# A change to a kernel

A Trainium2 kernel in Tile. Each change is traced through the code before it is run; then its result is given, and at the end why.

## The inputs

From the reference program:

~~~python
D_MODEL = 1024
BATCH = 1
SEQ = 1024
DEPTH = 1
D_MIX = D_MODEL
GLA_WIDTH = D_MIX // 2
S5_WIDTH = D_MIX - GLA_WIDTH
GLA_HEADS = 4
GLA_DV = GLA_WIDTH // GLA_HEADS
GLA_DK = GLA_DV // 2
GLA_LOWRANK = 16
GLA_TAU = 16.0
GLA_CHUNK = 64
S5_CH = 16
S5_GROUPS = S5_WIDTH // S5_CH
S5_STATE = 64
DT_MIN = 1e-3
DT_MAX = 1e-1
N_EXPERTS = 32
TOP_K = 4
D_FF = D_MODEL
SWIGLU_ALPHA = 1.702
SWIGLU_LIMIT = 7.0
MOE_BLOCK = 128
EPS = 1e-6
Q_COLS = GLA_HEADS * GLA_DK
K_COLS = GLA_HEADS * GLA_DK
V_COLS = GLA_WIDTH
G_COLS = GLA_WIDTH
A_COLS = GLA_LOWRANK
U_COLS = S5_WIDTH
N_IN = Q_COLS + K_COLS + V_COLS + G_COLS + A_COLS + U_COLS
SPLITS = [Q_COLS, Q_COLS + K_COLS, Q_COLS + K_COLS + V_COLS, Q_COLS + K_COLS + V_COLS + G_COLS,
          Q_COLS + K_COLS + V_COLS + G_COLS + A_COLS]
kernel_name = "hymba_gla_s5_moe_block"
~~~

The reference program's inputs, by name, type and shape:

~~~text
x: float32 [1, 1024, 1024]
c: float32 [1, 1024]
ada_w: float32 [1, 1024, 6144]
ada_b: float32 [1, 6144]
mix_pre_g: float32 [1, 1024]
mix_post_g: float32 [1, 1024]
ffn_pre_g: float32 [1, 1024]
ffn_post_g: float32 [1, 1024]
w_in: float32 [1, 1024, 2064]
w_alpha: float32 [1, 16, 256]
b_alpha: float32 [1, 256]
gla_norm_g: float32 [1, 128]
s5_lambda_re: float32 [1, 32, 64]
s5_lambda_im: float32 [1, 32, 64]
s5_log_dt: float32 [1, 32]
s5_b_re: float32 [1, 32, 64, 16]
s5_b_im: float32 [1, 32, 64, 16]
s5_c_re: float32 [1, 32, 16, 64]
s5_c_im: float32 [1, 32, 16, 64]
s5_d: float32 [1, 32, 16]
s5_glu_w: float32 [1, 512, 512]
s5_glu_b: float32 [1, 512]
w_out: float32 [1, 1024, 1024]
router_w: float32 [1, 1024, 32]
router_b: float32 [1, 32]
exp_w_gu: float32 [1, 32, 1024, 2048]
exp_b_gu: float32 [1, 32, 2048]
exp_w_down: float32 [1, 32, 1024, 1024]
exp_b_down: float32 [1, 32, 1024]
~~~

## The kernel

This version passes the check below. Parts that the changes do not touch are left out, as marked.

~~~python
from contextlib import ExitStack
import math
import numpy as np
import concourse.bass as bass
import concourse.tile as tile
from concourse import mybir
from concourse.bass import ds
from concourse._compat import with_exitstack
F32 = mybir.dt.float32
F32R = mybir.dt.float32r
F16 = mybir.dt.float16
I32 = mybir.dt.int32
U32 = mybir.dt.uint32
AF = mybir.ActivationFunctionType
OP = mybir.AluOpType
AX = mybir.AxisListType
PSUM = bass.MemoryType.PSUM
DRAM = bass.MemoryType.DRAM
T = 1024
D = 1024
KD = 8
EPS = 1e-6
NG = 32
NE = 32
MAGIC = 12582912.0
LS = T + 128
CAPS = [396, 272, 260, 252, 248, 228, 204, 192, 184, 180, 172, 164, 164, 148, 140, 128, 120, 116, 112, 108, 104, 96,
        92, 92, 88, 80, 68, 60, 56, 48, 40, 36]
def rows_bcast(ap, n, p=128):
    return bass.AP(tensor=ap.tensor, offset=ap.offset, ap=[[0, p], [1, n]])
@with_exitstack
def hybrid_layer_kernel(ctx: ExitStack, tc: tile.TileContext, I, out, dbg=None):
    nc = tc.nc
    V, A, P, PE, SP = nc.vector, nc.scalar, nc.gpsimd, nc.tensor, nc.sync
    sb = ctx.enter_context(tc.tile_pool(name="sb", bufs=1))
    dr = ctx.enter_context(tc.tile_pool(name="dr", bufs=1, space=DRAM))
    ps = ctx.enter_context(tc.tile_pool(name="ps", bufs=1, space=PSUM))
    SBKB = 78.75
    S = sb.tile([128, int(SBKB * 256)], F32, name="S")
    SLOT_KB = {"A": 8, "B": 8, "C": 8.0625, "E": 8}
    ctx.enter_context(tc.manual_schedule())
    def slot(tag, dt=F32):
        n = int(SLOT_KB[tag[0]] * 256)
        return sb.tile([128, n], dt, name=tag, tag=tag)
    def carve(base, kb, *dims):
        n = 1
        for d in dims:
            n *= d
        o = int(round(kb * 256))
        v = base[:, o:o + n]
        if len(dims) == 2:
            v = v.rearrange("p (a b) -> p a b", a=dims[0])
        elif len(dims) == 3:
            v = v.rearrange("p (a b c) -> p a b c", a=dims[0], b=dims[1])
        return v
    def view(kb, *dims, dt=F32):
        n = 1
        for d in dims:
            n *= d
        o = int(round(kb * 256))
        w = n if dt in (F32, F32R, I32, U32) else n // 2
        assert o + w <= int(SBKB * 256), (kb, dims)
        v = S[:, o:o + w]
        if dt != F32:
            v = v.bitcast(dt)
        if len(dims) == 2:
            v = v.rearrange("p (a b) -> p a b", a=dims[0])
        elif len(dims) == 3:
            v = v.rearrange("p (a b c) -> p a b c", a=dims[0], b=dims[1])
        elif len(dims) == 4:
            v = v.rearrange("p (a b c d) -> p a b c d", a=dims[0], b=dims[1], c=dims[2])
        return v
    class Ring:
        def __init__(self, kbs, *dims, dt=F32):
            self.v = [view(kb, *dims, dt=dt) for kb in kbs]
            self.i = -1
        def next(self):
            self.i += 1
            return self.v[self.i % len(self.v)]
    small_at = [64]
    def small(*dims, dt=F32):
        n = 1
        for d in dims:
            n *= d
        kb = small_at[0]
        small_at[0] += n / 256
        return view(kb, *dims, dt=dt)
    def bank(tag, bufs, *dims, dt=F32):
        return ps.tile([128] + list(dims), dt, name=tag, tag=tag, bufs=bufs)
    def mmb(*dims):
        return bank("mm", 3, *dims)
    def trb(*dims):
        return bank("tr", 2, *dims)
    def axb(*dims):
        return bank("ax", 3, *dims)
    def tt(e, o, a, b, op):
        e.tensor_tensor(o, a, b, op=op)
    def mul(o, a, b, e=None):
        (e or V).tensor_tensor(o, a, b, op=OP.mult)
    def add(o, a, b, e=None):
        (e or V).tensor_tensor(o, a, b, op=OP.add)
    def sub(o, a, b, e=None):
        (e or V).tensor_tensor(o, a, b, op=OP.subtract)
    def ts(o, a, s1, op0, s2=None, op1=None, e=None):
        if op1 is None:
            (e or V).tensor_scalar(o, a, s1, None, op0=op0)
        else:
            (e or V).tensor_scalar(o, a, s1, s2, op0=op0, op1=op1)
    def stt(o, a, s, b, op0, op1, **kw):
        V.scalar_tensor_tensor(o, a, s, b, op0=op0, op1=op1, **kw)
    def bc(ap, axis, n):
        u = ap.unsqueeze(axis)
        shape = list(u.shape)
        shape[axis] = n
        return u.to_broadcast(shape)
    def copyA(o, i, scale=None):
        if scale is None:
            A.activation(o, i, AF.Copy)
        else:
            A.activation(o, i, AF.Copy, scale=scale)
    ident = small(128)
    b1 = slot("B1")
    jp = carve(b1, 0, 128).bitcast(I32)
    P.iota(jp, pattern=[[1, 128]], base=0, channel_multiplier=-1)
    ts(ident, jp, 0.0, OP.is_equal)
    before = small(128)
    ts(before, jp, 0.0, OP.is_gt)
    ones = small(128)
# ... lines 129 to 159 left out
        P.dma_start(braw[i], bass.AP(tensor=a_.tensor, offset=a_.offset, ap=[[16, 128], [2048, 16], [1, 16]]))
# ... lines 161 to 174 left out
    def rsqrt_newton(r, v, t):
        A.activation(r, v, AF.Sqrt)
        V.reciprocal(r, r)
        stt(t, v, r, r, OP.mult, OP.mult) if list(v.shape)[1] == 1 else (mul(t, v, r), mul(t, t, r))
        ts(t, t, -0.5, OP.mult, 1.5, OP.add)
        mul(r, r, t)
# ... lines 181 to 217 left out
    sc_at = [4.0]
    def tmp16(dt=F32):
        sc_at[0] += 16 / 256
        v = carve(e0, sc_at[0] - 16 / 256, 16)
        return v if dt == F32 else v.bitcast(dt)
# ... lines 223 to 231 left out
        for c_ in (1 / 720.0, 1 / 120.0, 1 / 24.0, 1 / 6.0, 0.5, 1.0):
# ... lines 233 to 284 left out
    mul(fi, t0_, den)
    def cmul(o, x, y, t, neg_im=False):
        mul(t[0], x[0], y[0])
        mul(t[1], x[1], y[1])
        sub(o[0], t[0], t[1])
        mul(t[0], x[0], y[1])
        mul(t[1], x[1], y[0])
        if neg_im:
            stt(o[1], t[0], -1.0, t[1], OP.mult, OP.subtract)
        else:
            add(o[1], t[0], t[1])
# ... lines 296 to 314 left out
    tb = [carve(c0, i, 16, 16) for i in range(2)]
    cmul(bb, braw, [bc(fr, 2, 16), bc(fi, 2, 16)], tb)
    for i in range(2):
        pt = trb(4, 128)
        for q in range(4):
            PE.transpose(pt[:, q], craw[i][:, q], ident)
        for g2 in range(2):
            src = pt[64 * g2:64 * g2 + 64].rearrange("p q (g b h) -> p (q g) b h", g=4, b=2)[:, :, g2, :]
            V.tensor_copy(ct[i][64 * g2:64 * g2 + 64], src)
    rot = [carve(slot("E2"), 0, 16, 128), carve(slot("E3"), 0, 16, 128)]
    c1t = slot("C1")
    V.memset(rot[0][:, :, 0:1], 1.0)
    V.memset(rot[1][:, :, 0:1], 0.0)
    wk, wn = u8a, u8b
    n = 1
    while n < 128:
        tr4 = [carve(c1t, 4 * i, 16, n) for i in range(2)]
        cmul([rot[i][:, :, n:2 * n] for i in range(2)], [rot[i][:, :, 0:n] for i in range(2)],
             [bc(wk[i], 2, n) for i in range(2)], tr4)
        if 2 * n < 128:
            cmul(wn, wk, wk, t16)
            wk, wn = wn, wk
        n *= 2
    eye16 = carve(c0, 7, 16)
    V.tensor_reduce(eye16, ident.rearrange("p (s h) -> p h s", h=16), axis=AX.X, op=OP.add)
    dmat = carve(e1, 0, 32, 16)
    mul(dmat, dbc.rearrange("p (g h) -> p g h", h=16), bc(eye16, 1, 32))
    G = [view(24, 32, 64), view(32, 32, 64)]
    T_d = dr.tile([128, 32, 8, 16], F32, name="T_d")
    CA_d = dr.tile([128, 2, 16, 128], F32, name="CA_d")
    U_d = dr.tile([512, 8, 128], F32, name="U_d")
    Y_d = dr.tile([512, 8, 128], F32, name="Y_d")
    zt = carve(b1, 2, 512)
    V.memset(zt, 0.0)
    for q in range(8):
        P.dma_start(T_d[:, 4 * q:4 * q + 4].rearrange("p g t h -> p (g t h)"), zt)
    NR = T + 128
    hn2_d = dr.tile([NR, D], F32, name="hn2_d")
    ff_d = dr.tile([NR, D], F32, name="ff_d")
    h_d = dr.tile([T, D], F32, name="h_d")
    L_d = dr.tile([NE * LS, 2], I32, name="L_d")
    for q in range(2):
        P.dma_start(hn2_d[T:NR, 512 * q:512 * q + 512], zt)
    for b in range(NR // 128):
        for q in range(2):
            P.dma_start(ff_d[128 * b:128 * b + 128, 512 * q:512 * q + 512], zt)
    linit = carve(b1, 4, LS // 4, 2).bitcast(I32)
    P.memset(linit, 0)
    P.iota(linit[:, :, 0], pattern=[[1, LS // 4]], base=0, channel_multiplier=LS // 4)
    ts(linit[:, :, 0], linit[:, :, 0], 127, OP.bitwise_and, T, OP.bitwise_or)
    P.dma_start(L_d.rearrange("(p j) c -> p (j c)", p=128), linit.rearrange("p j c -> p (j c)"))
    for hf in range(4):
        ca = [carve(c0, 2.25 * i, 4, 144) for i in range(2)]
        ca4 = [c_.rearrange("p g (d h) -> p g d h", h=16) for c_ in ca]
        kr = carve(e1, 2, 8, 8, 16)
        for sg_ in range(2):
            gl2 = slice(2 * sg_, 2 * sg_ + 2)
            gs = slice(4 * hf + 2 * sg_, 4 * hf + 2 * sg_ + 2)
            tg = [carve(c0, 4.5 + 1.125 * i, 2, 9, 16) for i in range(2)]
            pas = [bc(pa[i][:, 0:9, gs].rearrange("p s g -> p g s"), 3, 16) for i in range(2)]
            cmul([c_[:, gl2] for c_ in ca4], pas, [bc(ct[i][:, gs], 2, 9) for i in range(2)], tg, neg_im=True)
            rep = [carve(e1, 6 + i, 2, 8, 16) for i in range(2)]
            for i in range(2):
                copyA(rep[i], bc(bb[i][:, gs], 2, 8))
            for g2 in range(2):
                pk = axb(2, 128)
                pr = slice(64 * g2, 64 * g2 + 64)
                for gp in range(2):
                    for i in range(2):
                        PE.matmul(pk[:, gp], rep[i][pr, gp].rearrange("p s h -> p (s h)"),
                                  ca[i][pr, 2 * sg_ + gp, 0:128], start=(i == 0), stop=(i == 1))
                copyA(kr.rearrange("p (a b) t h -> p a b (t h)", b=2)[:, gl2, g2], pk)
        for i in range(2):
            SP.dma_start(CA_d[:, i, 4 * hf:4 * hf + 4], ca[i][:, :, 16:144])
        add(kr[:, :, 0, :], kr[:, :, 0, :], dmat[:, 8 * hf:8 * hf + 8, :])
        for s_ in range(8):
            t_ = 7 - s_
            SP.dma_start(T_d[16 * s_:16 * s_ + 16, 8 * hf:8 * hf + 8, t_:8, :],
                         kr[16 * s_:16 * s_ + 16, :, 0:8 - t_, :])
    ada_part(0)
    ada_part(1)
    a1 = small(8)
    stt(a1, mod[:, 8:16], 1.0, g_mpre, OP.add, OP.mult)
    hnh, hnl = [], []
    c1t = slot("C1")
    hx_r = [carve(c1t, 0, 1024), carve(c1t, 4, 1024)]
    for k in range(8):
# ... lines 402 to 408 left out
        t_ = slot(f"A{k}", F32R)
# ... lines 410 to 413 left out
    for hf in range(8):
        gs = slice(2 * hf, 2 * hf + 2)
# ... lines 416 to 426 left out
    def split_w(src, K, n):
        wcount[0] += 1
        w_ = slot(f"B{wcount[0] % 2}", F32R)
        st = ws_r.next()[:, 0:K, 0:n]
        wh, wl = carve(w_, 0, 8, 128)[:, 0:K, 0:n], carve(w_, 4, 8, 128)[:, 0:K, 0:n]
        SP.dma_start(st, src)
        copyA(wh, st)
        sub(wl, st, wh.bitcast(F32))
        return wh, wl
    def mm3(o, wh, wl, xh, xl, K):
        n = 0
        for a_, b_ in ((wh, xh), (wl, xh), (wh, xl)):
            for k in range(K):
                PE.matmul(o, a_(k), b_(k), start=(n == 0), stop=(n == 3 * K - 1))
                n += 1
    def project(c0, n, evac):
        wh, wl = split_w(I["w_in"][0, :, c0:c0 + n].rearrange("(k p) c -> p k c", p=128), 8, n)
        for half in range(2):
            o = mmb(512)
            cols = slice(512 * half, 512 * half + 512)
            mm3(o[0:n], lambda k: wh[:, k], lambda k: wl[:, k], lambda k: hnh[k][:, cols], lambda k: hnl[k][:, cols], 8)
            evac(half, o, cols)
# ... lines 449 to 451 left out
    def load_u(hf, dst):
        for s_ in range(8):
            SP.dma_start(dst[16 * s_:16 * s_ + 16],
                         bass.AP(tensor=U_d.tensor, offset=U_d.offset + hf * 256 * 1024 + (7 - s_) * 128,
                                 ap=[[1024, 16], [16384, 16], [1, 128]]))
    for c in range(4):
        ut = ut_r[c % 2]
        def ev_u(half, o, cols, ut=ut):
            copyA(ut[:, :, 64 * half:64 * half + 64], o.rearrange("p (n t) -> p t n", t=8))
        project(1552 + 128 * c, 128, ev_u)
# ... lines 462 to 464 left out
    alr = view(0, 1024)
    def ev_a(half, o, cols):
        V.tensor_copy(alr[0:16, cols], o[0:16])
    project(1536, 16, ev_a)
    qd, kd = view(16, 2, 1024), carve(slot("E0"), 0, 2, 1024)
    bcum = carve(slot("E1"), 0, 2, 1024)
    for dst, c0 in ((kd, 256), (qd, 0)):
        for c in range(2):
            def ev_c(half, o, cols, dst=dst, c=c):
                copyA(dst[:, c, cols], o)
            project(c0 + 128 * c, 128, ev_c)
# ... lines 476 to 491 left out
    W = [carve(slot("C0"), 0, 16, 129), carve(slot("C1"), 0, 16, 129)]
# ... lines 493 to 527 left out
    for hf in range(2):
        T8, U8 = view(24, 16, 128), view(32, 16, 128)
        e3 = slot("E3")
# ... lines 531 to 548 left out
        for t_ in range(8):
            SP.dma_start(bass.AP(tensor=Y_d.tensor, offset=Y_d.offset + hf * 256 * 1024 + t_ * 128,
                                 ap=[[1024, 16], [16384, 16], [1, 128]]), y8[16 * t_:16 * t_ + 16])
    yT = view(0, 4, 1024)
    e3 = slot("E3")
# ... lines 554 to 558 left out
        cols = slice(512 * half, 512 * half + 512)
# ... lines 560 to 575 left out
        e2 = carve(e3, 4, 16, 64)
        sub(e2, bc(b3[:, :, 63], 2, 64), b3)
        A.activation(e2, e2, AF.Exp, scale=1.0 / 16)
# ... lines 579 to 586 left out
    e3 = slot("E3")
    vt_r = [carve(e3, 0, 1024), carve(e3, 4, 1024)]
    for c in range(4):
        vT = vt_r[c % 2]
        def ev_v(half, o, cols, vT=vT, c=c):
            copyA(vT[:, cols], o)
            pt = trb(4, 128)
            for j in range(4):
                PE.transpose(pt[:, j], vT[:, 512 * half + 128 * j:512 * half + 128 * j + 128], ident)
            V.tensor_copy(vtok[:, 4 * half:4 * half + 4, 128 * c:128 * c + 128], pt)
        project(512 + 128 * c, 128, ev_v)
    og = view(40, 4, 1024)
    for c in range(4):
        def ev_g(half, o, cols, c=c):
            A.activation(og[:, c, cols], o, AF.Silu)
            ts(og[:, c, cols], og[:, c, cols], glag, OP.mult)
# ... lines 603 to 606 left out
    for blk in range(8):
        t_ = slot(f"A{blk}", F32R)
# ... lines 609 to 620 left out
    for blk in range(8):
# ... lines 622 to 629 left out
        pt = trb(2, 128)
# ... lines 631 to 680 left out
        st = ws_r.next().rearrange("p a b -> p (a b)")
        t_ = slot(wo_at[k], F32R)
# ... lines 683 to 689 left out
    G1, G2, SH2 = view(0, 1024), view(4, 1024), view(8, 1024)
    def row_bcast(dst, col):
        for hf in range(2):
            pt = trb(4, 128)
            for j in range(4):
                PE.transpose(pt[:, j], col(4 * hf + j).to_broadcast([128, 128]), ident)
            copyA(dst[:, 512 * hf:512 * hf + 512], pt.rearrange("p a b -> p (a b)"))
# ... lines 697 to 707 left out
    P.iota(iota_e, pattern=[[1, 32]], base=0, channel_multiplier=0, allow_small_or_imprecise_dtypes=True)
    tok0 = small(1, dt=I32)
    P.iota(tok0, pattern=[[1, 1]], base=0, channel_multiplier=1)
# ... lines 711 to 721 left out
    for blk in range(8):
# ... lines 723 to 725 left out
        for hf in range(2):
# ... lines 727 to 736 left out
        for hf in range(2):
# ... lines 738 to 742 left out
        A.activation(jnk, ht, AF.Square, accum_out=s2[:, 0:1])
# ... lines 744 to 749 left out
        for hf in range(2):
# ... lines 751 to 764 left out
        V.tensor_reduce(sm1, ga, axis=AX.X, op=OP.add)
# ... lines 766 to 768 left out
        tt(V, oh, bc(iota_e, 1, 4), bc(xf, 2, 32), OP.is_equal)
        V.tensor_reduce(msk, oh.rearrange("p j e -> p e j"), axis=AX.X, op=OP.add)
        pp = axb(32)
        PE.matmul(pp, before, msk, start=True, stop=False)
        PE.matmul(pp, ones, mcum, start=False, stop=True)
        tt(V, oh2, oh, bc(pp, 1, 4), OP.mult)
        V.tensor_reduce(adf, oh2, axis=AX.X, op=OP.add)
        stt(adi, xf, float(LS), adf, OP.mult, OP.add)
        add(mcum, mcum, msk)
        ts(rec[:, :, 0], tok0.to_broadcast([128, 4]), float(128 * blk), OP.add)
        for j in range(4):
            P.memset(spacer, 0.0)
            st_ = P.indirect_dma_start(out=L_d, out_offset=bass.IndirectOffsetOnAxis(ap=adi[:, j:j + 1], axis=0),
                                       in_=rec[:, j], in_offset=None)
            for o_ in scat:
                tc.declare_no_dep(st_.ins, o_.ins, reason="each record has its own place")
            scat.append(st_)
    if dbg:
        dbg("logits", logits_dbg); dbg("L", L_d); dbg("hn2", hn2_d); dbg("h", h_d)
    pc = axb(64)
    PE.matmul(pc[:, 0:32], ones, mcum, start=True, stop=True)
    PE.matmul(pc[0:32, 32:33], mcum, ones[:, 0:1], start=True, stop=True)
    cnt = small(2)
    krow = small(32)
    ecol = small(1)
    P.iota(ecol, pattern=[[1, 1]], base=0, channel_multiplier=1, allow_small_or_imprecise_dtypes=True)
    stt(krow, pc[:, 0:32], 64.0, iota_e, OP.mult, OP.subtract)
    V.tensor_copy(cnt[0:32, 0:1], pc[0:32, 32:33])
    stt(cnt[0:32, 1:2], pc[0:32, 32:33], 64.0, ecol[0:32], OP.mult, OP.subtract)
    gtm, rank, pm = small(32), small(1), small(32)
    ts(gtm[0:32], krow[0:32], cnt[0:32, 1:2], OP.is_gt)
    V.tensor_reduce(rank[0:32], gtm[0:32], axis=AX.X, op=OP.add)
    ts(pm[0:32], iota_e[0:32], rank[0:32], OP.is_equal)
    po = axb(64)
    PE.matmul(po[0:1, 0:32], ecol[0:32], pm[0:32], start=True, stop=True)
    PE.matmul(po[:, 32:64], cnt[0:32, 0:1].to_broadcast([32, 128]), pm[0:32], start=True, stop=True)
    erow = small(32, dt=I32)
    V.tensor_copy(erow[0:1], po[0:1, 0:32])
    capr = small(32)
    for r in range(NE):
        P.memset(capr[:, r:r + 1], float(CAPS[r]))
    ov, nb, starts, jf_, om, ent = small(32), small(32), small(32), small(1), small(32), small(2)
    sub(ov, po[:, 32:64], capr)
    nbt = view(54, 32, 8)
    k128 = small(8)
    P.iota(k128, pattern=[[128, 8]], base=0, channel_multiplier=0, allow_small_or_imprecise_dtypes=True)
    tt(V, nbt, bc(ov, 2, 8), bc(k128, 1, 32), OP.is_gt)
    V.tensor_reduce(nb, nbt, axis=AX.X, op=OP.add)
    V.tensor_tensor_scan(ov, ones[:, 0:32], nb, 0.0, OP.mult, OP.add)
    sub(starts, ov, nb)
    tt(V, om, starts, ecol.to_broadcast([128, 32]), OP.is_le)
    tt(V, nb, ov, ecol.to_broadcast([128, 32]), OP.is_gt)
    mul(om, om, nb)
    stt(starts, starts, -128.0, capr, OP.mult, OP.add)
    pe2 = axb(32)
    PE.matmul(pe2, ecol[0:32].to_broadcast([32, 128]), pm[0:32], start=True, stop=True)
    mul(nb, om, pe2)
    V.tensor_reduce(ent[:, 0:1], nb, axis=AX.X, op=OP.add)
    mul(nb, om, starts)
    V.tensor_reduce(ent[:, 1:2], nb, axis=AX.X, op=OP.add)
    stt(ent[:, 1:2], ecol, 128.0, ent[:, 1:2], OP.mult, OP.add)
    V.tensor_reduce(jf_, om, axis=AX.X, op=OP.add)
    mul(ent[:, 1:2], ent[:, 1:2], jf_)
    pe3 = axb(130)
    for q in range(2):
        PE.matmul(pe3[0:1, 64 * q:64 * q + 64], ent[0:64, q:q + 1], ident[0:64, 0:64], start=True, stop=True)
    PE.matmul(pe3[0:1, 128:129], jf_, ones[:, 0:1], start=True, stop=True)
    otab = small(132, dt=I32)
    V.tensor_copy(otab[0:1, 0:129], pe3[0:1, 0:129])
    bgu = view(60, 16, 32)
    bdn = view(62, 8, 32)
    braw2 = view(40, 3072)
    SP.dma_start(braw2[0:32, 0:2048], I["exp_b_gu"][0])
    SP.dma_start(braw2[0:32, 2048:3072], I["exp_b_down"][0])
    pbg = axb(16, 32)
    for j in range(16):
        PE.matmul(pbg[:, j], braw2[0:32, 128 * j:128 * j + 128], pm[0:32], start=True, stop=True)
    V.tensor_copy(bgu, pbg)
    pbd = axb(8, 32)
    for j in range(8):
        PE.matmul(pbd[:, j], braw2[0:32, 2048 + 128 * j:2048 + 128 * j + 128], pm[0:32], start=True, stop=True)
    V.tensor_copy(bdn, pbd)
    wst_tags = [f"A{i}" for i in range(8)] + ["B0", "B1", "C0", "C1"]
    wst_n = [0]
    def wst():
        wst_n[0] += 1
        return carve(slot(wst_tags[wst_n[0] % len(wst_tags)]), 0, 8, 256)
    xg_r = Ring([0, 4, 8], 1024)
    yt_r = Ring([12, 16], 1024)
    xT_at = [20, 32.5]
    aT_at = [45]
    tmp_n = 5
    tcount, tcur = [0], [None]
    lst_r = [small(4, 2, dt=I32) for _ in range(3)]
    def moe_tokens(lt, x_, xT, cb, b):
        P.indirect_dma_start(out=x_[0:cb], out_offset=None, in_=hn2_d,
                             in_offset=bass.IndirectOffsetOnAxis(ap=lt[0:cb, b, 0:1], axis=0))
        for hf in range(2):
            pt = trb(4, 128)
            for k in range(4):
                PE.transpose(pt[:, k, 0:cb], x_[0:cb, 128 * (4 * hf + k):128 * (4 * hf + k) + 128], ident[0:cb, 0:cb])
            V.tensor_copy(xT[:, 4 * hf:4 * hf + 4, 128 * b:128 * b + cb], pt[:, :, 0:cb])
    def tmp(C):
        if tcount[0] % 3 == 0:
            tcur[0] = slot("E2" if tcount[0] % 2 else "E0")
        tcount[0] += 1
        return carve(tcur[0], 2 * (tcount[0] % 3), C)
    def swiglu(aT_f, pg, pu, bg, bu, C):
        g_, s_, u_ = tmp(C), tmp(C), tmp(C)
        ts(g_, pg, bg, OP.add, 7.0, OP.min)
        A.activation(s_, g_, AF.Sigmoid, scale=1.702)
        ts(u_, pu, bu, OP.add, 7.0, OP.min)
        ts(u_, u_, -7.0, OP.max, 1.0, OP.add)
        mul(g_, g_, s_, e=P)
        mul(aT_f, g_, u_, e=P)
    def moe_body(e, C, lt, bias, par):
        NB = (C + 127) // 128
        xT = view(xT_at[par], 8, C)
        for b in range(NB):
            moe_tokens(lt, xg_r.next(), xT, min(128, C - 128 * b), b)
        aT = view(aT_at[0], 8, C)
        for c in range(4):
            wt = []
            for q in range(2):
                st = wst()
                SP.dma_start(st, I["exp_w_gu"][0][ds(e, 1), :, 1024 * q + 256 * c:1024 * q + 256 * c + 256]
                             .rearrange("o (k p) c -> p (o k) c", p=128))
                wt.append(st)
            for j in range(2):
                f_ = 2 * c + j
                pg, pu = mmb(512), mmb(512)
                for w_, o_ in zip(wt, (pg, pu)):
                    for k in range(8):
                        PE.matmul(o_[:, 0:C], w_[:, k, 128 * j:128 * j + 128], xT[:, k], start=(k == 0), stop=(k == 7))
                swiglu(aT[:, f_], pg[:, 0:C], pu[:, 0:C], bias[f_], bias[8 + f_], C)
        yT = [carve(slot(t_), 0, 4, C) for t_ in ("E1", "E3")]
        for c in range(4):
            st = wst()
            SP.dma_start(st, I["exp_w_down"][0][ds(e, 1), :, 256 * c:256 * c + 256]
                         .rearrange("o (k p) c -> p (o k) c", p=128))
            for j in range(2):
                d_ = 2 * c + j
                py = axb(512)
                for k in range(8):
                    PE.matmul(py[:, 0:C], st[:, k, 128 * j:128 * j + 128], aT[:, k], start=(k == 0), stop=(k == 7))
                A.activation(yT[d_ // 4][:, d_ % 4], py[:, 0:C], AF.Identity, bias=bias[16 + d_])
        for b in range(NB):
            moe_out(lt, yT, min(128, C - 128 * b), b)
    def moe_out(lt, yT, cb, b):
        yt = yt_r.next()
        for hf in range(2):
            pt = trb(4, 128)
            for k in range(4):
                PE.transpose(pt[0:cb, k], yT[hf][:, k, 128 * b:128 * b + cb], ident)
            copyA(yt[0:cb, 512 * hf:512 * hf + 512], pt[0:cb].rearrange("p a b -> p (a b)"),
                  scale=lt[0:cb, b, 1:2].bitcast(F32))
        P.indirect_dma_start(out=ff_d, out_offset=bass.IndirectOffsetOnAxis(ap=lt[0:cb, b, 0:1], axis=0),
                             in_=yt[0:cb], in_offset=None, compute_op=OP.add)
    for r in range(NE):
        e = SP.value_load(erow[0:1, r:r + 1], min_val=0, max_val=NE - 1)
        lt = lst_r[r % 3]
        NB = (CAPS[r] + 127) // 128
        SP.dma_start(lt[:, 0:NB], L_d.rearrange("(e s) c -> e s c", e=NE)[ds(e, 1), 0:128 * NB]
                     .rearrange("o (b p) c -> p (o b) c", p=128))
        moe_body(e, CAPS[r], lt, [bgu[:, j, r:r + 1] for j in range(16)] + [bdn[:, j, r:r + 1] for j in range(8)], r % 2)
    nov = nc.values_load(otab[0:1, 128:129], min_val=0, max_val=64)
    with tc.For_i(0, nov, 1) as it:
        e = SP.value_load(otab[0:1, ds(it, 1)], min_val=0, max_val=NE - 1)
        base = SP.value_load(otab[0:1, ds(it + 64, 1)], min_val=0, max_val=T - 1)
        lt = lst_r[0]
        SP.dma_start(lt[:, 0], L_d[ds(e * LS + base, 128)])
        SP.dma_start(braw2[0:16, 0:128], I["exp_b_gu"][0][ds(e, 1)].rearrange("o (a b) -> (o a) b", b=128))
        SP.dma_start(braw2[16:24, 0:128], I["exp_b_down"][0][ds(e, 1)].rearrange("o (a b) -> (o a) b", b=128))
        bcol = view(63, 24)
        pt = trb(24)
        PE.transpose(pt, braw2[0:24, 0:128], ident[0:24, 0:24])
        V.tensor_copy(bcol, pt)
        moe_body(e, 128, lt, [bcol[:, j:j + 1] for j in range(24)], 0)
    fcol = small(8)
    mul(fcol, mod[:, 40:48], g_fpost)
    GF = view(12, 1024)
    row_bcast(GF, lambda j: fcol[:, j:j + 1])
    f_r = Ring([16, 20, 24], 1024)
    hh_r = Ring([28, 32, 36], 1024)
    jf = view(40, 1024)
    for blk in range(8):
        ft, ht = f_r.next(), hh_r.next()
        SP.dma_start(ft, ff_d[128 * blk:128 * blk + 128])
        SP.dma_start(ht, h_d[128 * blk:128 * blk + 128])
        A.activation(jf, ft, AF.Square, accum_out=s2[:, 0:1])
        ts(sm1, s2[:, 0:1], 1.0 / D, OP.mult, EPS, OP.add)
        rsqrt_newton(rr2, sm1, tr2)
        stt(ft, ft, rr2, GF, OP.mult, OP.mult)
        add(ft, ft, ht)
        SP.dma_start(out[0, 128 * blk:128 * blk + 128], ft)
_INS = ["x", "c", "ada_w", "ada_b", "mix_pre_g", "mix_post_g", "ffn_pre_g", "ffn_post_g", "w_in", "w_alpha", "b_alpha",
        "gla_norm_g", "s5_lambda_re", "s5_lambda_im", "s5_log_dt", "s5_b_re", "s5_b_im", "s5_c_re", "s5_c_im", "s5_d",
        "s5_glu_w", "s5_glu_b", "w_out", "router_w", "router_b", "exp_w_gu", "exp_b_gu", "exp_w_down", "exp_b_down"]
def kernel(**inputs):
    import concourse.bacc as bacc
    from concourse.bass_utils import run_bass_kernel_spmd
    nc = bacc.Bacc("TRN2", target_bir_lowering=False, num_devices=1)
    arrays, aps = {}, {}
    for name in _INS:
        a = np.ascontiguousarray(inputs[name])
        arrays[f"in_{name}_dram"] = a
        aps[name] = nc.dram_tensor(f"in_{name}_dram", a.shape, mybir.dt.from_np(a.dtype), kind="ExternalInput").ap()
    out = nc.dram_tensor("out_0_dram", (1, T, D), F32, kind="ExternalOutput").ap()
    with tile.TileContext(nc) as tc:
        hybrid_layer_kernel(tc, aps, out)
    r = run_bass_kernel_spmd(nc, [arrays], core_ids=[0])
    return r.results[0]["out_0_dram"]
~~~

## The check

Each version is built for the chip and then run in the instruction-level simulator with its race detector on. The run must end, and the outputs must be finite and agree with the reference within bounds. A version can fail by a data race, a semaphore race, a deadlock, NaN or inf, wrong values, a read of memory that it has not written, or a refusal by the build. The simulator fills memory that was never written with NaN and refuses most reads of bytes that still belong to an earlier tile. Tile gives a tile its slot at its first write; tiles of one tag take their slots in the order in which the code first writes them, while other ready work may be reordered; a deadlock over slots is found when the kernel is built. The race detector takes semaphore waits and drains, with what follows from them, as order. Queue order serves between TensorE's matmuls and transposes, except in the row-tile case below; on another engine it does not order a compute instruction's write after an earlier compute instruction's read, whatever the distance. It also counts as data races, when nothing orders them, two engines on one PSUM bank and 32-partition quadrant, reads included; two matmuls from different row tiles of one tiling mode into one bank and quadrant; and two Pool instructions in which different Q7 cores both read or both write the same 16 partitions, the cores being counted from each operand's start partition. A wait on an engine's compute instruction covers its earlier compute instructions. Most reads of SBUF or PSUM bytes last written under another tensor's name are refused, padding included.

## Change 1, to the kernel above

~~~diff
--- before.py
+++ after.py
@@ -26,6 +26,11 @@
 LS = T + 128
 CAPS = [396, 272, 260, 252, 248, 228, 204, 192, 184, 180, 172, 164, 164, 148, 140, 128, 120, 116, 112, 108, 104, 96,
         92, 92, 88, 80, 68, 60, 56, 48, 40, 36]
+GROUPS = [[6, 21, 10, 19], [8, 17, 9, 20], [1, 23, 14, 25], [11, 15, 12, 16], [0, 30, 24, 28], [2, 27, 13, 18],
+          [4, 29, 7, 22], [3, 26, 5, 31]]
+WS = 4096.0
+XS = 16.0
+G_MAX = 7.0 / (1.0 + math.exp(-1.702 * 7.0))
 def rows_bcast(ap, n, p=128):
     return bass.AP(tensor=ap.tensor, offset=ap.offset, ap=[[0, p], [1, n]])
 @with_exitstack
@@ -350,14 +355,14 @@
         P.dma_start(T_d[:, 4 * q:4 * q + 4].rearrange("p g t h -> p (g t h)"), zt)
     NR = T + 128
     hn2_d = dr.tile([NR, D], F32, name="hn2_d")
-    ff_d = dr.tile([NR, D], F32, name="ff_d")
+    ff_d = [dr.tile([NR, D // 2], F32, name=f"ff_d{i}") for i in range(2)]
     h_d = dr.tile([T, D], F32, name="h_d")
     L_d = dr.tile([NE * LS, 2], I32, name="L_d")
     for q in range(2):
         P.dma_start(hn2_d[T:NR, 512 * q:512 * q + 512], zt)
     for b in range(NR // 128):
         for q in range(2):
-            P.dma_start(ff_d[128 * b:128 * b + 128, 512 * q:512 * q + 512], zt)
+            P.dma_start(ff_d[q][128 * b:128 * b + 128], zt)
     linit = carve(b1, 4, LS // 4, 2).bitcast(I32)
     P.memset(linit, 0)
     P.iota(linit[:, :, 0], pattern=[[1, LS // 4]], base=0, channel_multiplier=LS // 4)
@@ -807,143 +812,331 @@
     capr = small(32)
     for r in range(NE):
         P.memset(capr[:, r:r + 1], float(CAPS[r]))
-    ov, nb, starts, jf_, om, ent = small(32), small(32), small(32), small(1), small(32), small(2)
-    sub(ov, po[:, 32:64], capr)
-    nbt = view(54, 32, 8)
-    k128 = small(8)
-    P.iota(k128, pattern=[[128, 8]], base=0, channel_multiplier=0, allow_small_or_imprecise_dtypes=True)
-    tt(V, nbt, bc(ov, 2, 8), bc(k128, 1, 32), OP.is_gt)
-    V.tensor_reduce(nb, nbt, axis=AX.X, op=OP.add)
-    V.tensor_tensor_scan(ov, ones[:, 0:32], nb, 0.0, OP.mult, OP.add)
-    sub(starts, ov, nb)
-    tt(V, om, starts, ecol.to_broadcast([128, 32]), OP.is_le)
-    tt(V, nb, ov, ecol.to_broadcast([128, 32]), OP.is_gt)
-    mul(om, om, nb)
-    stt(starts, starts, -128.0, capr, OP.mult, OP.add)
+    cr, k128 = small(64), small(8)
+    V.tensor_copy(cr[:, 0:32], po[:, 32:64])
     pe2 = axb(32)
     PE.matmul(pe2, ecol[0:32].to_broadcast([32, 128]), pm[0:32], start=True, stop=True)
-    mul(nb, om, pe2)
-    V.tensor_reduce(ent[:, 0:1], nb, axis=AX.X, op=OP.add)
-    mul(nb, om, starts)
-    V.tensor_reduce(ent[:, 1:2], nb, axis=AX.X, op=OP.add)
-    stt(ent[:, 1:2], ecol, 128.0, ent[:, 1:2], OP.mult, OP.add)
-    V.tensor_reduce(jf_, om, axis=AX.X, op=OP.add)
-    mul(ent[:, 1:2], ent[:, 1:2], jf_)
-    pe3 = axb(130)
-    for q in range(2):
-        PE.matmul(pe3[0:1, 64 * q:64 * q + 64], ent[0:64, q:q + 1], ident[0:64, 0:64], start=True, stop=True)
-    PE.matmul(pe3[0:1, 128:129], jf_, ones[:, 0:1], start=True, stop=True)
-    otab = small(132, dt=I32)
-    V.tensor_copy(otab[0:1, 0:129], pe3[0:1, 0:129])
-    bgu = view(60, 16, 32)
-    bdn = view(62, 8, 32)
+    V.tensor_copy(cr[:, 32:64], pe2)
+    P.iota(k128, pattern=[[128, 8]], base=0, channel_multiplier=0, allow_small_or_imprecise_dtypes=True)
+    otf = small(2, 132)
+    ov, nb, starts, jf_, om, ent = small(32), small(32), small(32), small(1), small(32), small(2)
+    def overflow_table(i, cap):
+        nbt = view(54, 32, 8)
+        if cap is None:
+            V.tensor_copy(ov, cr[:, 0:32])
+        else:
+            sub(ov, cr[:, 0:32], cap)
+        tt(V, nbt, bc(ov, 2, 8), bc(k128, 1, 32), OP.is_gt)
+        V.tensor_reduce(nb, nbt, axis=AX.X, op=OP.add)
+        V.tensor_tensor_scan(ov, ones[:, 0:32], nb, 0.0, OP.mult, OP.add)
+        sub(starts, ov, nb)
+        tt(V, om, starts, ecol.to_broadcast([128, 32]), OP.is_le)
+        tt(V, nb, ov, ecol.to_broadcast([128, 32]), OP.is_gt)
+        mul(om, om, nb)
+        if cap is None:
+            ts(starts, starts, -128.0, OP.mult)
+        else:
+            stt(starts, starts, -128.0, cap, OP.mult, OP.add)
+        mul(nb, om, cr[:, 32:64])
+        V.tensor_reduce(ent[:, 0:1], nb, axis=AX.X, op=OP.add)
+        mul(nb, om, starts)
+        V.tensor_reduce(ent[:, 1:2], nb, axis=AX.X, op=OP.add)
+        stt(ent[:, 1:2], ecol, 128.0, ent[:, 1:2], OP.mult, OP.add)
+        V.tensor_reduce(jf_, om, axis=AX.X, op=OP.add)
+        mul(ent[:, 1:2], ent[:, 1:2], jf_)
+        pe3 = axb(130)
+        for q in range(2):
+            PE.matmul(pe3[0:1, 64 * q:64 * q + 64], ent[0:64, q:q + 1], ident[0:64, 0:64], start=True, stop=True)
+        PE.matmul(pe3[0:1, 128:129], jf_, ones[:, 0:1], start=True, stop=True)
+        V.tensor_copy(otf[0:1, i, 0:129], pe3[0:1, 0:129])
+    overflow_table(0, capr)
+    overflow_table(1, None)
+    e2, e3 = slot("E2"), slot("E3")
+    bgu, bdn = carve(e3, 4, 16, 32), carve(e3, 6, 8, 32)
     braw2 = view(40, 3072)
     SP.dma_start(braw2[0:32, 0:2048], I["exp_b_gu"][0])
     SP.dma_start(braw2[0:32, 2048:3072], I["exp_b_down"][0])
     pbg = axb(16, 32)
     for j in range(16):
         PE.matmul(pbg[:, j], braw2[0:32, 128 * j:128 * j + 128], pm[0:32], start=True, stop=True)
-    V.tensor_copy(bgu, pbg)
+    V.tensor_copy(bgu[:, 0:8], pbg[:, 0:8])
+    ts(bgu[:, 8:16], pbg[:, 8:16], 1.0, OP.add)
     pbd = axb(8, 32)
     for j in range(8):
         PE.matmul(pbd[:, j], braw2[0:32, 2048 + 128 * j:2048 + 128 * j + 128], pm[0:32], start=True, stop=True)
     V.tensor_copy(bdn, pbd)
-    wst_tags = [f"A{i}" for i in range(8)] + ["B0", "B1", "C0", "C1"]
-    wst_n = [0]
-    def wst():
-        wst_n[0] += 1
-        return carve(slot(wst_tags[wst_n[0] % len(wst_tags)]), 0, 8, 256)
-    xg_r = Ring([0, 4, 8], 1024)
-    yt_r = Ring([12, 16], 1024)
-    xT_at = [20, 32.5]
-    aT_at = [45]
-    tmp_n = 5
-    tcount, tcur = [0], [None]
-    lst_r = [small(4, 2, dt=I32) for _ in range(3)]
-    def moe_tokens(lt, x_, xT, cb, b):
+    ST = [carve(slot(f"A{i}"), 0, 8, 256) for i in range(7)]
+    WH, WL = [], []
+    for tg_ in ("B0", "B1", "C0", "C1", "E0", "E1"):
+        t_ = slot(tg_)
+        WH.append(carve(t_, 0, 8, 128).bitcast(F16))
+        WL.append(carve(t_, 4, 8, 128).bitcast(F16))
+    NST, NWS = len(ST), len(WH)
+    a7 = slot("A7")
+    yt_r = [carve(a7, 2 * i, 512) for i in range(3)]
+    gacc = carve(a7, 6, 500)
+    V.memset(gacc, 0.0)
+    sw_r = [(carve(t_, o, 512), carve(t_, o + 2, 512)) for t_, o in ((e2, 0), (e2, 4), (e3, 0))]
+    CG = max(sum(CAPS[r] for r in g) for g in GROUPS)
+    XKB = CG * 32 / 1024
+    X0, A0, Y0, XG0 = 0, XKB, 2 * XKB, 2 * XKB + 2 * CAPS[0] / 64
+    assert XG0 + 12 <= 64, XG0
+    xg_r = Ring([XG0, XG0 + 4, XG0 + 8], 1024)
+    n_acc = [0]
+    NBS = [(c_ + 127) // 128 for c_ in CAPS]
+    lst = small(sum(NBS), 2, dt=I32)
+    RS = 1.0 / (WS * XS)
+    def acc_col():
+        n_acc[0] += 1
+        return gacc[:, n_acc[0] - 1:n_acc[0]]
+    class Expert:
+        pass
+    ex = {}
+    for g in GROUPS:
+        at = 0
+        for r in g:
+            x = ex[r] = Expert()
+            C = CAPS[r]
+            x.r, x.C, x.NB, x.first = r, C, NBS[r], sum(NBS[:r])
+            x.xh, x.xl = (view(X0 + (at + i * C) / 64, 8, C, dt=F16) for i in range(2))
+            x.ah, x.al = (view(A0 + (at + i * C) / 64, 8, C, dt=F16) for i in range(2))
+            x.lt = lst[:, x.first:x.first + x.NB]
+            x.bias = [bgu[:, j, r:r + 1] for j in range(16)] + [bdn[:, j, r:r + 1] for j in range(8)]
+            x.e = None
+            at += 2 * C
+    L3 = L_d.rearrange("(e s) c -> e s c", e=NE)
+    def load_list(x):
+        x.e = SP.value_load(erow[0:1, x.r:x.r + 1], min_val=0, max_val=NE - 1)
+        SP.dma_start(x.lt, L3[ds(x.e, 1), 0:128 * x.NB].rearrange("o (b p) c -> p (o b) c", p=128))
+    chunks, units, steps = [], [], {}
+    for gi, g in enumerate(GROUPS):
+        for c in range(4):
+            for r in g:
+                for js in ([(0, 1)] if CAPS[r] <= 256 else [(0,), (1,)]):
+                    units.append(("gu", ex[r], c, js, len(chunks)))
+                chunks += [(ex[r], "exp_w_gu", 1024 * q + 256 * c) for q in range(2)]
+        if gi + 1 < len(GROUPS):
+            steps[len(units)] = gi + 1
+        for r in g:
+            for c in range(4):
+                for js in ([(0, 1)] if CAPS[r] <= 256 else [(0,), (1,)]):
+                    units.append(("dn", ex[r], c, js, len(chunks)))
+                chunks.append((ex[r], "exp_w_down", 256 * c))
+    def load_chunk(n):
+        if n < len(chunks):
+            x, name, col = chunks[n]
+            SP.dma_start(ST[n % NST], I[name][0][ds(x.e, 1), :, col:col + 256].rearrange("o (k p) c -> p (o k) c", p=128))
+    def split_chunk(n):
+        st, wh, wl = ST[n % NST], WH[n % NWS], WL[n % NWS]
+        copyA(wh, st, scale=WS)
+        stt(wl, st, WS, wh, OP.mult, OP.subtract, accum_out=acc_col())
+    def xg_load(x, b):
+        cb = min(128, x.C - 128 * b)
+        x_ = xg_r.next()
         P.indirect_dma_start(out=x_[0:cb], out_offset=None, in_=hn2_d,
-                             in_offset=bass.IndirectOffsetOnAxis(ap=lt[0:cb, b, 0:1], axis=0))
+                             in_offset=bass.IndirectOffsetOnAxis(ap=x.lt[0:cb, b, 0:1], axis=0))
+        return x, b, cb, x_
+    def xg_split(x, b, cb, x_):
         for hf in range(2):
             pt = trb(4, 128)
             for k in range(4):
                 PE.transpose(pt[:, k, 0:cb], x_[0:cb, 128 * (4 * hf + k):128 * (4 * hf + k) + 128], ident[0:cb, 0:cb])
-            V.tensor_copy(xT[:, 4 * hf:4 * hf + 4, 128 * b:128 * b + cb], pt[:, :, 0:cb])
-    def tmp(C):
-        if tcount[0] % 3 == 0:
-            tcur[0] = slot("E2" if tcount[0] % 2 else "E0")
-        tcount[0] += 1
-        return carve(tcur[0], 2 * (tcount[0] % 3), C)
-    def swiglu(aT_f, pg, pu, bg, bu, C):
-        g_, s_, u_ = tmp(C), tmp(C), tmp(C)
-        ts(g_, pg, bg, OP.add, 7.0, OP.min)
-        A.activation(s_, g_, AF.Sigmoid, scale=1.702)
-        ts(u_, pu, bu, OP.add, 7.0, OP.min)
-        ts(u_, u_, -7.0, OP.max, 1.0, OP.add)
-        mul(g_, g_, s_, e=P)
-        mul(aT_f, g_, u_, e=P)
-    def moe_body(e, C, lt, bias, par):
-        NB = (C + 127) // 128
-        xT = view(xT_at[par], 8, C)
-        for b in range(NB):
-            moe_tokens(lt, xg_r.next(), xT, min(128, C - 128 * b), b)
-        aT = view(aT_at[0], 8, C)
+            o_ = (slice(None), slice(4 * hf, 4 * hf + 4), slice(128 * b, 128 * b + cb))
+            copyA(x.xh[o_], pt[:, :, 0:cb], scale=XS)
+            stt(x.xl[o_], pt[:, :, 0:cb], XS, x.xh[o_], OP.mult, OP.subtract, accum_out=acc_col())
+    def products(o, n, cols, mh, ml):
+        wh, wl = WH[n % NWS], WL[n % NWS]
+        for k in range(8):
+            PE.matmul(o, wh[:, k, cols], mh[:, k], start=(k == 0), stop=False)
+            PE.matmul(o, wh[:, k, cols], ml[:, k], start=False, stop=False)
+            PE.matmul(o, wl[:, k, cols], mh[:, k], start=False, stop=(k == 7))
+    n_sw, n_y, n_mm, n_dn_ = [0], [0], [0], [0]
+    MM = [mmb(512) for _ in range(3)] + [axb(512)]
+    DN = [axb(512) for _ in range(2)]
+    def mm_bank():
+        n_mm[0] += 1
+        return MM[n_mm[0] % 4]
+    def dn_bank():
+        n_dn_[0] += 1
+        return DN[n_dn_[0] % 2]
+    yT_of = {}
+    def run_unit(kind, x, c, js, n):
+        C, nj = x.C, len(js)
+        if kind == "gu":
+            pp_ = [mm_bank() for _ in range(2)]
+            for q in range(2):
+                for i, j in enumerate(js):
+                    products(pp_[q][:, i * C:i * C + C], n + q, slice(128 * j, 128 * j + 128), x.xh, x.xl)
+            gs, u_ = sw_r[n_sw[0] % len(sw_r)]
+            n_sw[0] += 1
+            f0 = 2 * c + js[0]
+            def first():
+                for i in range(nj):
+                    A.activation(gs[:, i * C:i * C + C], pp_[0][:, i * C:i * C + C], AF.Gelu_apprx_sigmoid,
+                                 bias=x.bias[f0 + i], scale=RS)
+                for i in range(nj):
+                    A.activation(u_[:, i * C:i * C + C], pp_[1][:, i * C:i * C + C], AF.Identity,
+                                 bias=x.bias[8 + f0 + i], scale=RS)
+                ts(u_[:, 0:nj * C], u_[:, 0:nj * C], 8.0, OP.min, -6.0, OP.max)
+                stt(gs[:, 0:nj * C], gs[:, 0:nj * C], G_MAX, u_[:, 0:nj * C], OP.min, OP.mult)
+            def second():
+                g3 = gs[:, 0:nj * C].rearrange("p (j c) -> p j c", j=nj)
+                copyA(x.ah[:, f0:f0 + nj], g3, scale=XS)
+                stt(x.al[:, f0:f0 + nj], g3, XS, x.ah[:, f0:f0 + nj], OP.mult, OP.subtract)
+            return first, second
+        pd = dn_bank()
+        for i, j in enumerate(js):
+            products(pd[:, i * C:i * C + C], n, slice(128 * j, 128 * j + 128), x.ah, x.al)
+        if c % 2 == 0 and js[0] == 0:
+            n_y[0] += 1
+            yT_of[x.r] = view(Y0 + (n_y[0] % 2) * CAPS[0] / 64, 4, C)
+        yT = yT_of[x.r]
+        def first():
+            for i, j in enumerate(js):
+                A.activation(yT[:, 2 * (c % 2) + j], pd[:, i * C:i * C + C], AF.Identity,
+                             bias=x.bias[16 + 2 * c + j], scale=RS)
+        if c % 2 == 0 or js[-1] == 0:
+            return first, None
+        return first, lambda: outs.append((x, c // 2, yT))
+    n_yt = [0]
+    def moe_out(lt, yT, cb, b, h):
+        yt = yt_r[n_yt[0] % len(yt_r)]
+        n_yt[0] += 1
+        pt = trb(4, 128)
+        for k in range(4):
+            PE.transpose(pt[0:cb, k], yT[:, k, 128 * b:128 * b + cb], ident)
+        copyA(yt[0:cb], pt[0:cb].rearrange("p a b -> p (a b)"), scale=lt[0:cb, b, 1:2].bitcast(F32))
+        P.indirect_dma_start(out=ff_d[h], out_offset=bass.IndirectOffsetOnAxis(ap=lt[0:cb, b, 0:1], axis=0),
+                             in_=yt[0:cb], in_offset=None, compute_op=OP.add)
+    outs, todo, gq = [], [], []
+    for r in GROUPS[0]:
+        load_list(ex[r])
+    for n in range(NST):
+        load_chunk(n)
+    gq = [(ex[r], b) for r in GROUPS[0] for b in range(NBS[r])]
+    sp_ = [xg_load(*q) for q in gq[:3]]
+    for i in range(len(gq)):
+        xg_split(*sp_[i])
+        if i + 3 < len(gq):
+            sp_.append(xg_load(*gq[i + 3]))
+    n_split, done = 0, -1
+    rest = None
+    listed = 1
+    for i, u in enumerate(units):
+        if u[0] == "gu" and listed < len(GROUPS) and GROUPS[listed - 1][0] == u[1].r and u[2] == 0 and u[3][0] == 0:
+            for r in GROUPS[listed]:
+                load_list(ex[r])
+            listed += 1
+        if i in steps:
+            todo = [(ex[r], b) for r in GROUPS[steps[i]] for b in range(NBS[r])]
+            sp_ = [xg_load(*q) for q in todo[:3]]
+            n_todo, n_dn = 0, 0
+        while n_split < len(chunks) and n_split <= max(done + NWS, u[4] + (2 if u[0] == "gu" else 1) - 1):
+            split_chunk(n_split)
+            load_chunk(n_split + NST)
+            n_split += 1
+        now = run_unit(*u)
+        if rest:
+            rest[0]()
+        if rest and rest[1]:
+            rest[1]()
+        done = rest_done if rest else -1
+        rest = now
+        rest_done = u[4] + (1 if u[0] == "gu" else 0) - (0 if u[3][-1] == 1 else (2 if u[0] == "gu" else 1))
+        if u[0] == "dn":
+            if todo:
+                n_dn += 1
+                while n_todo < len(todo) and n_todo * 14 < n_dn * len(todo):
+                    xg_split(*sp_[n_todo])
+                    if n_todo + 3 < len(todo):
+                        sp_.append(xg_load(*todo[n_todo + 3]))
+                    n_todo += 1
+        if outs and (len(outs) > 1 or u[1] is not outs[0][0] or u[2] // 2 != outs[0][1]):
+            x, h, yT = outs.pop(0)
+            for b in range(x.NB):
+                moe_out(x.lt, yT, min(128, x.C - 128 * b), b, h)
+        if todo and i + 1 < len(units) and units[i + 1][0] == "gu":
+            while n_todo < len(todo):
+                xg_split(*sp_[n_todo])
+                if n_todo + 3 < len(todo):
+                    sp_.append(xg_load(*todo[n_todo + 3]))
+                n_todo += 1
+            todo = []
+    for f_ in rest:
+        if f_:
+            f_()
+    for x, h, yT in outs:
+        for b in range(x.NB):
+            moe_out(x.lt, yT, min(128, x.C - 128 * b), b, h)
+    good, bad = small(1), small(2)
+    V.tensor_reduce(good, gacc, axis=AX.X, op=OP.add)
+    ts(good, good, 0.0, OP.mult, 0.0, OP.is_equal)
+    pq = trb(1)
+    PE.matmul(pq, ones, good, start=True, stop=True)
+    ts(bad[:, 0:1], pq, 127.5, OP.is_lt)
+    sub(otf[0:1, 1], otf[0:1, 1], otf[0:1, 0])
+    otab = small(134, dt=I32)
+    stt(otab[0:1, 0:132], otf[0:1, 1], bad[0:1, 0:1], otf[0:1, 0], OP.mult, OP.add)
+    ts(otab[0:1, 132:133], bad[0:1, 0:1], float(NR // 128), OP.mult)
+    nov = nc.values_load(otab[0:1, 128:129], min_val=0, max_val=64)
+    nzr = nc.values_load(otab[0:1, 132:133], min_val=0, max_val=NR // 128)
+    zt = view(Y0, 512)
+    with tc.For_i(0, nzr, 1) as it:
+        V.memset(zt, 0.0)
+        for q in range(2):
+            SP.dma_start(ff_d[q][ds(it * 128, 128)], zt)
+    def float_block(e, lt, bias):
+        C = 128
+        x_, xT, aT = xg_r.next(), view(0, 8, C), view(4, 8, C)
+        P.indirect_dma_start(out=x_, out_offset=None, in_=hn2_d,
+                             in_offset=bass.IndirectOffsetOnAxis(ap=lt[:, 0, 0:1], axis=0))
+        for hf in range(2):
+            pt = trb(4, 128)
+            for k in range(4):
+                PE.transpose(pt[:, k], x_[:, 128 * (4 * hf + k):128 * (4 * hf + k) + 128], ident)
+            V.tensor_copy(xT[:, 4 * hf:4 * hf + 4], pt)
         for c in range(4):
-            wt = []
             for q in range(2):
-                st = wst()
-                SP.dma_start(st, I["exp_w_gu"][0][ds(e, 1), :, 1024 * q + 256 * c:1024 * q + 256 * c + 256]
+                SP.dma_start(ST[q + 2 * (c % 2)], I["exp_w_gu"][0][ds(e, 1), :, 1024 * q + 256 * c:1024 * q + 256 * c + 256]
                              .rearrange("o (k p) c -> p (o k) c", p=128))
-                wt.append(st)
             for j in range(2):
                 f_ = 2 * c + j
-                pg, pu = mmb(512), mmb(512)
-                for w_, o_ in zip(wt, (pg, pu)):
+                pp_ = [mm_bank()[:, 0:C] for _ in range(2)]
+                for q in range(2):
                     for k in range(8):
-                        PE.matmul(o_[:, 0:C], w_[:, k, 128 * j:128 * j + 128], xT[:, k], start=(k == 0), stop=(k == 7))
-                swiglu(aT[:, f_], pg[:, 0:C], pu[:, 0:C], bias[f_], bias[8 + f_], C)
-        yT = [carve(slot(t_), 0, 4, C) for t_ in ("E1", "E3")]
+                        PE.matmul(pp_[q], ST[q + 2 * (c % 2)][:, k, 128 * j:128 * j + 128], xT[:, k], start=(k == 0),
+                                  stop=(k == 7))
+                g_, u_ = sw_r[j][0][:, 0:C], sw_r[j][1][:, 0:C]
+                A.activation(g_, pp_[0], AF.Gelu_apprx_sigmoid, bias=bias[f_])
+                ts(u_, pp_[1], bias[8 + f_], OP.add, 8.0, OP.min)
+                ts(u_, u_, -6.0, OP.max)
+                stt(aT[:, f_], g_, G_MAX, u_, OP.min, OP.mult)
         for c in range(4):
-            st = wst()
+            yT = view(Y0 + 2 * (c // 2), 4, C)
+            st = ST[4 + c % 2]
             SP.dma_start(st, I["exp_w_down"][0][ds(e, 1), :, 256 * c:256 * c + 256]
                          .rearrange("o (k p) c -> p (o k) c", p=128))
             for j in range(2):
-                d_ = 2 * c + j
-                py = axb(512)
+                pd = dn_bank()[:, 0:C]
                 for k in range(8):
-                    PE.matmul(py[:, 0:C], st[:, k, 128 * j:128 * j + 128], aT[:, k], start=(k == 0), stop=(k == 7))
-                A.activation(yT[d_ // 4][:, d_ % 4], py[:, 0:C], AF.Identity, bias=bias[16 + d_])
-        for b in range(NB):
-            moe_out(lt, yT, min(128, C - 128 * b), b)
-    def moe_out(lt, yT, cb, b):
-        yt = yt_r.next()
-        for hf in range(2):
-            pt = trb(4, 128)
-            for k in range(4):
-                PE.transpose(pt[0:cb, k], yT[hf][:, k, 128 * b:128 * b + cb], ident)
-            copyA(yt[0:cb, 512 * hf:512 * hf + 512], pt[0:cb].rearrange("p a b -> p (a b)"),
-                  scale=lt[0:cb, b, 1:2].bitcast(F32))
-        P.indirect_dma_start(out=ff_d, out_offset=bass.IndirectOffsetOnAxis(ap=lt[0:cb, b, 0:1], axis=0),
-                             in_=yt[0:cb], in_offset=None, compute_op=OP.add)
-    for r in range(NE):
-        e = SP.value_load(erow[0:1, r:r + 1], min_val=0, max_val=NE - 1)
-        lt = lst_r[r % 3]
-        NB = (CAPS[r] + 127) // 128
-        SP.dma_start(lt[:, 0:NB], L_d.rearrange("(e s) c -> e s c", e=NE)[ds(e, 1), 0:128 * NB]
-                     .rearrange("o (b p) c -> p (o b) c", p=128))
-        moe_body(e, CAPS[r], lt, [bgu[:, j, r:r + 1] for j in range(16)] + [bdn[:, j, r:r + 1] for j in range(8)], r % 2)
-    nov = nc.values_load(otab[0:1, 128:129], min_val=0, max_val=64)
+                    PE.matmul(pd, st[:, k, 128 * j:128 * j + 128], aT[:, k], start=(k == 0), stop=(k == 7))
+                A.activation(yT[:, 2 * (c % 2) + j], pd, AF.Identity, bias=bias[16 + 2 * c + j])
+            if c % 2:
+                moe_out(lt, yT, 128, 0, c // 2)
+    ltf = small(1, 2, dt=I32)
     with tc.For_i(0, nov, 1) as it:
         e = SP.value_load(otab[0:1, ds(it, 1)], min_val=0, max_val=NE - 1)
         base = SP.value_load(otab[0:1, ds(it + 64, 1)], min_val=0, max_val=T - 1)
-        lt = lst_r[0]
-        SP.dma_start(lt[:, 0], L_d[ds(e * LS + base, 128)])
-        SP.dma_start(braw2[0:16, 0:128], I["exp_b_gu"][0][ds(e, 1)].rearrange("o (a b) -> (o a) b", b=128))
-        SP.dma_start(braw2[16:24, 0:128], I["exp_b_down"][0][ds(e, 1)].rearrange("o (a b) -> (o a) b", b=128))
-        bcol = view(63, 24)
+        SP.dma_start(ltf[:, 0], L_d[ds(e * LS + base, 128)])
+        braw2 = view(Y0 + 4, 128)
+        SP.dma_start(braw2[0:16], I["exp_b_gu"][0][ds(e, 1)].rearrange("o (a b) -> (o a) b", b=128))
+        SP.dma_start(braw2[16:24], I["exp_b_down"][0][ds(e, 1)].rearrange("o (a b) -> (o a) b", b=128))
+        bcol = view(Y0 + 5, 24)
         pt = trb(24)
         PE.transpose(pt, braw2[0:24, 0:128], ident[0:24, 0:24])
         V.tensor_copy(bcol, pt)
-        moe_body(e, 128, lt, [bcol[:, j:j + 1] for j in range(24)], 0)
+        ts(bcol[:, 8:16], bcol[:, 8:16], 1.0, OP.add)
+        float_block(e, ltf, [bcol[:, j:j + 1] for j in range(24)])
     fcol = small(8)
     mul(fcol, mod[:, 40:48], g_fpost)
     GF = view(12, 1024)
@@ -953,7 +1146,8 @@
     jf = view(40, 1024)
     for blk in range(8):
         ft, ht = f_r.next(), hh_r.next()
-        SP.dma_start(ft, ff_d[128 * blk:128 * blk + 128])
+        for q in range(2):
+            SP.dma_start(ft[:, 512 * q:512 * q + 512], ff_d[q][128 * blk:128 * blk + 128])
         SP.dma_start(ht, h_d[128 * blk:128 * blk + 128])
         A.activation(jf, ft, AF.Square, accum_out=s2[:, 0:1])
         ts(sm1, s2[:, 0:1], 1.0 / D, OP.mult, EPS, OP.add)
~~~

### Trace

1. Hunks in order.
- Constants `GROUPS`, `WS`, `XS`, `G_MAX` are added.
- `ff_d` becomes two DRAM tiles [1152, 512]; the zeroing follows.
- The overflow table becomes `overflow_table(i, cap)`, run twice into `otf = small(2, 132)`; new `cr`.
- `bgu`, `bdn` move into slot E3; `ST` takes A0 to A6, `WH`/`WL` take B0, B1, C0, C1, E0, E1 as fp16; `yt_r` and `gacc` take A7; `sw_r` takes E2 and E3.
- The expert loop becomes a unit pipeline with fp16 high/low products; PSUM tiles `MM` (3 "mm", 1 "ax") and `DN` (2 "ax") are held throughout.
- A guard (`good`, `bad`) blends the tables into `otab = small(134)`; a zeroing loop and `float_block` follow.
- The final load of `ft` becomes two DMAs.

2. Space in `S`. Group sums: 204+96+172+108 = 580, 184+116+180+104 = 584, 272+92+140+80 = 584, 164+128+164+120 = 576, 396+40+88+56 = 580, 260+60+148+112 = 580, 248+48+192+92 = 580, 252+68+228+36 = 584. So `CG` = 584, `XKB` = 18.25, `Y0` = 36.5, `XG0` = 36.5 + 12.375 = 48.875, and 48.875 + 12 = 60.875 ≤ 64: the assert holds. A view of 8 × C fp16 takes C/64 KiB, the step used in `(at + i * C) / 64`, so the views tile exactly. New `small` words: 64 + 8 + 264 + 131 + 94 (`lst`, 47 blocks × 2) + 3 + 134 + 2 = 700. Removed: 131 + 8 + 132 + 24 = 295. Growth is 405 words, 1620 bytes. The earlier `small` calls are left out, so the total against 78.75 KiB cannot be formed.

3. PSUM slots. Tags hold 3 + 2 + 3 = 8 banks as before. Do the three new "ax" tiles find slots? `po`, `pe2`, both `pe3`, `pbg`, `pbd` all have their last reads (`V.tensor_copy(cr[:, 0:32], po[:, 32:64])` through `V.tensor_copy(bdn, pbd)`) before the first product. `pq = trb(1)` uses "tr", so no fourth "ax" tile is asked for. No slot cycle appears.

4. Accumulation groups. In `run_unit` two groups share a bank: `pp_[q][:, i * C:i * C + C]` for i = 0, 1, with 2C ≤ 512 because pairs are taken only when `CAPS[r] <= 256`. The Trainium skill, "PSUM — Partial Sum Buffer", says the first matmul of a group clears the written-bits of the whole bank, not the data. Group i = 0 ends all 24 matmuls before group i = 1 starts, so its sum stays intact.

5. Bank rotation. Unit 0 takes `MM[1]`, `MM[2]`; unit 1 takes `MM[3]`, `MM[0]`; unit 2 takes `MM[1]`, `MM[2]`. The `first()` of unit 0 is written right after the matmuls of unit 1, hence before unit 2. `DN` alternates the same way. In `xg_split`, ScalarE and VectorE both read `pt`, but the `stt` also reads `x.xh[o_]`, which the `copyA` writes, so it waits for it. It has one PSUM input only.

6. Weight ring. Trip 0: `done` = -1, limit max(5, 1) = 5, chunks 0 to 5 split into `WH[0..5]`, each followed by `load_chunk(n + 7)` into the stage just read. After trip 0 `done` stays -1, `rest_done` = 1. Trip 1 uses chunks 2, 3; `done` = 1. Trip 2: limit 7, chunks 6, 7 overwrite `WH[0]`, `WH[1]`, read by unit 0 only. For split experts (C > 256) the `(0,)` unit sets `rest_done` to `u[4] - 1`, so its chunks stay until the `(1,)` unit has run. `done` lags two units, at most 4 chunks behind the 6 slots. `load_chunk` runs at most 13 chunks ahead, a group has 48, and the next group's `x.e` is loaded at the first unit of the current one.

7. Guard columns. `acc_col()` is called 8 × 48 = 384 times by `split_chunk` and 2 × 47 = 94 times by `xg_split`: 478 ≤ 500, and `V.memset(gacc, 0.0)` covers the remaining 22. `gacc` spans words 1536 to 2035 of 2048 in A7, above the three `yt_r` views.

8. `yT` ring of two. Expert A: c = 0 takes buffer 1, c = 2 buffer 0. Its h = 0 entry is appended during the c = 2 trip and popped at once, as `u[2] // 2` = 1 differs from 0. Buffer 1 is next written by the `first()` of expert B's c = 0, two trips later or more. The `xh`/`xl` of the next group are filled only after `steps`, once all "gu" matmuls of the group are written. Both reuses come after their reads.

9. Arithmetic. Clamping up + bias to [-7, 7] and adding 1 equals clamping up + bias + 1 to [-6, 8], with the 1 added into `bgu[:, 8:16]`. Gate: g·sigmoid(1.702 g) rises above 7, so a minimum with `G_MAX` matches the old clamp, given that `Gelu_apprx_sigmoid` uses 1.702; the Trainium skill does not say so. The activation product is at most 7 × 8 × 16 = 896, inside fp16.

10. Who writes `otf` before it is read? It is `small(2, 132)`, 264 words. The only writer is `V.tensor_copy(otf[0:1, i, 0:129], pe3[0:1, 0:129])`: columns 0 to 128 of each row. The readers take full rows: `sub(otf[0:1, 1], otf[0:1, 1], otf[0:1, 0])` reads columns 0 to 131 of both, and `stt(otab[0:1, 0:132], otf[0:1, 1], bad[0:1, 0:1], otf[0:1, 0], ...)` again. Columns 129, 130, 131 of both rows have no writer in the new code.

11. Could earlier code have written them? `small` only advances `small_at` from 64 KiB, so no earlier `small` view overlaps `otf`. Every printed `view` lies below 64 KiB: `nbt` at 54 to 55, `braw2` at 40 to 52, `og` at 40 to 56. No printed line clears `S`. The old code wrote `otab[0:1, 0:129]` and read only indices up to 128, so its three spare columns were never touched. Some left-out lines use `view`; their offsets are not shown. On the printed lines, six words of partition 0 are read unwritten, outside any loop, on every run.

12. Where does it lead? The `sub` yields NaN in `otf[0, 1, 129:132]`, and the `stt` converts it into `otab[0, 129:132]`. The loads use index 128, index 132 and `it`, `it + 64` below 128, so the output would not carry it. The fault is the read itself, at the `sub`.

13. Remaining places. The `nzr` loop writes `zt` before its DMAs read it. `float_block` writes `xT` and `aT`, and the loop that calls it writes `bcol` and `braw2[0:24]`, before reading them. The scatter-adds to one `ff_d[h]` tile overlap as writes, and no `declare_no_dep` is placed on them, so Tile keeps their order.

14. Weighing. The read of `otf` columns 129 to 131 is certain on every schedule and comes after the main pipeline, in which steps 3 to 8 found no fault. A build refusal over the unseen `small` total or the 3-D `accum_out` operands is possible but not shown. The version is expected to stop at `sub(otf[0:1, 1], otf[0:1, 1], otf[0:1, 0])` on a read of memory never written; a report as NaN on the way is the second likeliest form.

Verdict before the run: it reads memory that it has not written, or goes out of bounds (chance of passing: 13 in 100).

### Result

The version read memory that it had not written, or went out of bounds.

~~~text
RuntimeError: Attempt to read data for sbuf tensor S_63 (id: 6) accessed memory that's partially uninitialized
~~~

## Trying a fix

Step 10 found this fault. The message's partially uninitialized tensor S_63 is the buffer `S`, in which `otf` lies with columns 129 to 131 unwritten. The repair limits the `sub` and the `stt` to the 129 written columns; no later line loads the spare ones.

~~~diff
--- before.py
+++ after.py
@@ -1075,7 +1075,7 @@
     PE.matmul(pq, ones, good, start=True, stop=True)
     ts(bad[:, 0:1], pq, 127.5, OP.is_lt)
-    sub(otf[0:1, 1], otf[0:1, 1], otf[0:1, 0])
+    sub(otf[0:1, 1, 0:129], otf[0:1, 1, 0:129], otf[0:1, 0, 0:129])
     otab = small(134, dt=I32)
-    stt(otab[0:1, 0:132], otf[0:1, 1], bad[0:1, 0:1], otf[0:1, 0], OP.mult, OP.add)
+    stt(otab[0:1, 0:129], otf[0:1, 1, 0:129], bad[0:1, 0:1], otf[0:1, 0, 0:129], OP.mult, OP.add)
     ts(otab[0:1, 132:133], bad[0:1, 0:1], float(NR // 128), OP.mult)
     nov = nc.values_load(otab[0:1, 128:129], min_val=0, max_val=64)
~~~

Both instructions now read exactly the columns that `overflow_table` writes. The loads of `otab` use index 128, index 132 and loop indices below 128, all written before them. Space, slots and order stay as they were. The remaining risk is a second fault in the two loops or the final stage, or wrong values, which the stop could have hidden; no printed line points to one. Chance of passing: 85 in 100.

The patched version passed the check.

The run confirms that narrowing both reads closes the fault, with the rest of the change as written; the patched version was not run on a chip. The patch cures the fault at its source, adds no order and gives up no overlap. The pass does not show that the `nzr` loop or `float_block` took a trip, nor does it test either narrowed line alone.

## Why change 1 failed

The check's rule decides the case: a VectorE read of bytes that were never written stops the run, whether or not the value is used later. Before the change, the kernel wrote `otab[0:1, 0:129]` of `small(132, dt=I32)` straight from PSUM and loaded only indices up to 128, so no instruction read its spare words.

By the code, only the checker objects. The stale words reach only the spare columns of `otf` and `otab`, and no load reads those of `otab`. A chip run of the failing version: not run.

The trace in hindsight. Steps 10 and 11 decided it. Step 8's "popped at once, as `u[2] // 2` = 1 differs from 0" holds for experts with capacity above 256 too, since h = 0 is appended one unit after `(1,)` of c = 1, which is the first c = 2 trip. The recounts 584 and 60.875 hold.

Steps 2 and 7 miscount the blocks: `NBS` sums to 4 + 3 + 3 + 12 × 2 + 17 = 51, not 47. So `lst` has 102 words, the new `small` words are 708, and the growth is 413 words or 1652 bytes. `acc_col()` is called 384 + 102 = 486 times, which leaves 14 columns of 500; the bound still holds.

Steps 2 and 11 rested on left-out lines, and step 9 on a guess about `Gelu_apprx_sigmoid`. The patched version settles, for the simulator, that the `small` total and the `accum_out` operands are accepted, and that the outputs with this gate are within bounds.

To carry over. When a scratch view is declared wider than the columns its writer fills, check every new reader that takes the whole row without a column slice, and compare its width with the writer's slice.
